# A change to a kernel

A Trainium2 kernel in raw Bass. Each change is traced through the code before it is run; then its result is given, and at the end why.

## The inputs

From the reference program:

~~~python
D_MODEL = 1024
BATCH = 1
SEQ = 512
DEPTH = 2
DEC_BATCH = 8
DEC_SEQ = 16
PAST_LEN = 128
CHUNK = 64
GROUP_W = D_MODEL // 4
HEAD_DIM = 64
N_HEADS_G = GROUP_W // HEAD_DIM
POOL_WINDOWS = (2, 4, 8, 16)
POOL_GW = GROUP_W // len(POOL_WINDOWS)
POOL_STATE = max(POOL_WINDOWS) - 1
CONV_W = 3
RWKV_DECAY_RANK = 32
RWKV_A_RANK = 32
RWKV_GATE_RANK = 64
RWKV_IN = 3 * GROUP_W + RWKV_DECAY_RANK + RWKV_A_RANK + RWKV_GATE_RANK
RWKV_SPLITS = (GROUP_W, 2 * GROUP_W, 3 * GROUP_W, 3 * GROUP_W + RWKV_DECAY_RANK,
               3 * GROUP_W + RWKV_DECAY_RANK + RWKV_A_RANK)
POOL_IN = GROUP_W
CONV_IN = 3 * GROUP_W
SB_IN = 3 * GROUP_W
PROJ_IN = POOL_IN + RWKV_IN + CONV_IN + SB_IN
PROJ_SPLITS = (POOL_IN, POOL_IN + RWKV_IN, POOL_IN + RWKV_IN + CONV_IN)
D_FF = 256 * ((8 * D_MODEL // 3 + 255) // 256)
Q_BLOCK = 128
RMS_EPS = 1e-6
GN_EPS = 64e-5
kernel_name = 'hybrid_stream_encoder_step'
_drawn_inputs = setup_inputs
def setup_inputs(seed: int = 0) -> dict:
    key = jax.random.key(seed)
    kk = jax.random.split(key, 32)
    L, D, G, H, N = DEPTH, D_MODEL, GROUP_W, N_HEADS_G, HEAD_DIM
    def nrm(i, shape, s):
        return jax.random.normal(kk[i], shape, jnp.float32) * s
    return {
        'x_prompt': nrm(0, (BATCH, SEQ, D), 1.0),
        'x_sample': nrm(1, (DEC_BATCH, DEC_SEQ, D), 1.0),
        'cache_sb_k': nrm(2, (L, DEC_BATCH, PAST_LEN, H, N), 1.0),
        'cache_sb_v': nrm(3, (L, DEC_BATCH, PAST_LEN, H, N), 1.0),
        'state_wkv': nrm(4, (L, DEC_BATCH, H, N, N), 0.5),
        'state_shift': nrm(5, (L, DEC_BATCH, RWKV_IN), 1.0),
        'state_conv': nrm(6, (L, DEC_BATCH, CONV_W - 1, G), 1.0),
        'state_pool': nrm(7, (L, DEC_BATCH, POOL_STATE, G), 1.0),
        'norm_g': 1.0 + nrm(8, (L, 6, D), 0.05),
        'ffn_w_gate': nrm(9, (L, 2, D, D_FF), D ** -0.5),
        'ffn_w_up': nrm(10, (L, 2, D, D_FF), D ** -0.5),
        'ffn_w_down': nrm(11, (L, 2, D_FF, D), D_FF ** -0.5),
        'w_in': nrm(12, (L, D, PROJ_IN), D ** -0.5),
        'w_out': nrm(13, (L, D, D), D ** -0.5),
        'pool_w': nrm(14, (L, len(POOL_WINDOWS), POOL_GW, POOL_GW), POOL_GW ** -0.5),
        'pool_scale': 1.0 + nrm(15, (L, G), 0.1),
        'rwkv_mu': jax.random.uniform(kk[16], (L, RWKV_IN), jnp.float32),
        'rwkv_w0': jax.random.uniform(kk[17], (L, G), jnp.float32, -6.0, -1.0),
        'rwkv_w2': nrm(18, (L, RWKV_DECAY_RANK, G), 0.1),
        'rwkv_a0': nrm(19, (L, G), 0.1),
        'rwkv_a2': nrm(20, (L, RWKV_A_RANK, G), 0.1),
        'rwkv_g2': nrm(21, (L, RWKV_GATE_RANK, G), RWKV_GATE_RANK ** -0.5),
        'rwkv_k_k': 1.0 + nrm(22, (L, G), 0.1),
        'rwkv_k_a': 1.0 + nrm(23, (L, G), 0.1),
        'rwkv_r_k': nrm(24, (L, H, N), 0.1),
        'rwkv_ln_w': 1.0 + nrm(25, (L, G), 0.05),
        'rwkv_ln_b': nrm(26, (L, G), 0.02),
        'conv_w': nrm(27, (L, CONV_W, G), CONV_W ** -0.5),
    }
def setup_inputs(seed=0):
    import zlib
    import numpy as np
    out = dict(_drawn_inputs(seed))
    spreads = {}
    factors = {'rwkv_ln_w': 3.159, 'rwkv_ln_b': 7.579}
    for name, (base, spread) in spreads.items():
        noise = np.random.default_rng([zlib.crc32(name.encode()), seed]).standard_normal(out[name].shape)
        drawn = base * np.exp(spread * noise) if base else spread * noise
        out[name] = __import__('jax').numpy.asarray(drawn.astype(out[name].dtype))
    for name, factor in factors.items():
        out[name] = (out[name] * factor).astype(out[name].dtype)
    return out
~~~

## The kernel

This version passes the check below. Parts that the changes do not touch are left out, as marked.

~~~python
import math
from contextlib import ExitStack
import concourse.bass as bass
from concourse import mybir
from concourse.alu_op_type import AluOpType as ALU
F32 = mybir.dt.float32
F32R = mybir.dt.float32r
ACT = mybir.ActivationFunctionType
P = 128
DEPTH, D, TP, NSTR, TS, PAST = 2, 1024, 512, 8, 16, 128
T = TP + NSTR * TS
TT = T // P
# ... lines 13 to 47 left out
NHALF = T // 2
KHALF = DC // 2
# ... lines 50 to 133 left out
def build(nc, io):
    es = ExitStack()
    with es:
        sems = {}
        def sem(name):
            name = STEP_OF[name][0] if name in STEP_OF else name
            if name not in sems:
                sems[name] = es.enter_context(nc.semaphore(name))
            return sems[name]
# ... lines 143 to 196 left out
        TS_ = sb("token_sums", [P, 3, KHALF, 2, NHALF], F32R, scope)
# ... lines 198 to 275 left out
        PS = es.enter_context(nc.psum_tensor("ps", [P, 8, 512], F32))
# ... lines 277 to 297 left out
        SECOND, FIRST, THIRD = range(3)
# ... lines 299 to 311 left out
        TBANKS = PS[:, 4:8, 0:NHALF]
# ... lines 313 to 512 left out
        def _(pool):
            def low(b, n=SLOTS, later=0):
                s, u = b % NSLOT, b // NSLOT
                pool.wait_ge(sem(f"hi_ready{s}"), u + 1 + later)
                nc.gpsimd.tensor_tensor(WLO[s][:, 0:n], RAW[s][:, 0:n], WHI[s][:, 0:n].bitcast(F32), ALU.subtract).then_inc(sem(f"lo_ready{s}"), 1)
# ... lines 518 to 531 left out
            def low_half(s, part):
                return nc.gpsimd.tensor_tensor(WLO[s][:, part], RAW[s][:, part], WHI[s][:, part].bitcast(F32), ALU.subtract)
            def sums_low(n, i, c):
# ... lines 535 to 540 left out
                nc.gpsimd.tensor_tensor(WLO[up][:], RAW[up][:], WHI[up][:].bitcast(F32), ALU.subtract).then_inc(sem(f"lo_ready{up}"), 1)
                pool.wait_ge(sem("fourth_high"), k)
                nc.gpsimd.tensor_tensor(XLO[:, X4], XRAW[:, X4], XHI[:, X4].bitcast(F32), ALU.subtract).then_inc(sem("fourth_low"), 1)
# ... lines 544 to 581 left out
        def _(act):
# ... lines 583 to 605 left out
                if i == 0:
                    act.wait_ge(sem("y_added"), adds_before(e + 1))
                else:
                    act.wait_ge(sem(f"late_added{g}"), late_count(e, i - 1))
                A(SCR[:, 0, GROUPS[g]], (YM if e % 3 == 1 else Y)[:, m, GROUPS[g]], ACT.Square).then_inc(sem(f"late_squares{g}"), 1)
            def last_squares(e, g):
                n = len(late_tiles(e))
                if g == 0:
                    act.wait_ge(sem("first_group"), first_groups(e, n))
                else:
                    after_use(tile_end(e, DC - 1))
                act.wait_ge(sem(f"late_added{g}"), late_count(e, n - 1))
                A(SCR[:, 0, GROUPS[g]], psetg(1, g), ACT.Square).then_inc(sem(f"y7_squares{g}"), 1)
            def last_copy(e):
                A((YM if e % 3 == 1 else Y)[:, DC - 1, GROUPS[1]], psetg(1, 1), ACT.Copy).then_inc(sem("y7_copied"), 1)
            def post_root(e, g):
                half = e % 3 != 1
                act.wait_ge(sem(f"norm_sums{g}"), 2 * e + 2)
                A(GCOLS[g], POST_SUMS[g], ACT.Sqrt, bias=EPSC[:, 1:2] if half else EPSC[:, 0:1], scale=(4.0 if half else 1.0) / D).then_inc(sem(f"norm_root{g}"), 1)
            def pre_root(p, g):
                act.wait_ge(sem(f"norm_sums{g}"), 2 * p + 1)
                A(GCOLS[g], PRE_SUMS[g], ACT.Sqrt, bias=EPSC[:, 0:1], scale=1.0 / D).then_inc(sem(f"norm_root{g}"), 1)
            def cross(p):
                e = p - 1
                if p:
                    late = late_tiles(e)
                    for i in range(len(late)):
                        late_squares(e, i, 0)
                        if i == 0 and p % 3 == 2:
                            round_weights(first_block(p))
                    last_squares(e, 0)
                    post_root(e, 0)
                    late_squares(e, 0, 1)
                if p == 3 * DEPTH:
                    last_squares(e, 1)
                    last_copy(e)
                    post_root(e, 1)
                    return
                b0 = first_block(p)
                if p % 3 != 2:
                    round_weights(b0)
                if p == 0:
                    round_weights(b0 + 1)
                    act.wait_ge(sem("vec_ready"), 1)
                if p == 3:
                    act.wait_ge(sem("vec_ready"), 2)
                rounds = {2: 1, 5: 2} if p else {1: 2}
                for k in range(DC):
                    x_high(p, 0, k)
                    if p and k == 1:
                        for i in range(1, len(late)):
                            late_squares(e, i, 1)
                    if p and k == 4:
                        last_squares(e, 1)
                        last_copy(e)
                    if k in rounds:
                        round_weights(b0 + rounds[k])
                for k in range(5):
                    x_square(p, 0, k)
                    if p and k == 1:
                        post_root(e, 1)
                round_weights(b0 + 3)
                for k in range(DC):
                    x_high(p, 1, k)
                    if k < 3:
                        x_square(p, 0, 5 + k)
                    x_square(p, 1, k)
                pre_root(p, 0)
                pre_root(p, 1)
            def y_square(e, m):
                act.wait_ge(sem("y_copied"), copies_before(e) + m + 1)
                if m >= 2:
                    act.wait_ge(sem("y_added"), adds_before(e) + m - 1)
                A(SGB if m else ACC[:], (YM if e % 3 == 1 else Y)[:, m, :], ACT.Square).then_inc(sem("y_squares"), 1)
            def silu(n, j):
                act.wait_ge(sem("gate_scaled"), n * FT + j + 1)
                A(SGB, SGB, ACT.Silu).then_inc(sem("silu"), 1)
            def base_second(n, l, f):
                act.wait_ge(sem("up_scaled"), n * FT + 2)
                for c in range(KHALF):
# ... lines 686 to 698 stand in the diff
                act.wait_ge(sem("gate_scaled"), i * 2 + (n * FT + c + 1))
                A(two_banks(c, A_), two_banks(c, A_), ACT.Silu).then_inc(sem("silu"), 1)
            def first_kept(n, i, c):
                act.wait_ge(sem("p1_in"), pair_count(n, i, c) + 1)
                A(P1S[:], bank(c, A_), ACT.Copy).then_inc(sem("p1_kept"), 1)
            def sums_high(n, i, c, first=False):
                k, (ug, uu) = pair_count(n, i, c) + 1, pair_blocks(n, i, c)
                gate, up = weight_slots(n, c)
                act.wait_ge(sem(f"raw_loaded{up}"), uu * 16)
                act.wait_ge(sem("up_scaled"), i * 2 + (n * FT + c - 1))
                A(weight_bank(c, B_), RAW[up][:, FRONT], ACT.Copy).then_inc(sem("a21_copied"), 1)
                act.wait_ge(sem(f"raw_loaded{gate}"), ug * 16)
                A(WHI[gate][:], RAW[gate][:], ACT.Copy).then_inc(sem(f"hi_ready{gate}"), 1)
                act.wait_ge(sem("third_weights"), k)
                A(WHI[up][:], RAW[up][:], ACT.Copy).then_inc(sem(f"hi_ready{up}"), 1)
                act.wait_ge(sem("second_weights"), k)
                if not first:
                    act.wait_ge(sem("p5_in"), k - 1)
                A(XHI[:, X1], weight_bank(c, B_), ACT.Copy).then_inc(sem("extra_highs"), 1)
                if not first:
                    act.wait_ge(sem("p6_in"), k - 1)
                A(XHI[:, X2], weight_bank(c, D_), ACT.Copy).then_inc(sem("extra_highs"), 1)
                act.wait_ge(sem("fourth_weights"), k)
                A(XHI[:, X4], XRAW[:, X4], ACT.Copy).then_inc(sem("fourth_high"), 1)
            def row_high(n, r):
                act.wait_ge(sem("hidden"), n * FT + r + 1)
                A(hidden_high(r), HU[:, r, :], ACT.Copy).then_inc(sem("hidden_hi"), 1)
            def ffn(l, f):
                n, b0, e, i0 = l * 2 + f, ffn_block(l, f), l * 3 + 2 * f, WINO_FROM // 2
                round_weights(b0 + 4)
                silu(n, 0)
                round_weights(b0 + 5)
                base_second(n, l, f)
                silu(n, 1)
                round_weights(b0 + 6)
                token_highs(n)
                round_weights(b0 + 7)
                silu(n, 2)
                sums_high(n, i0, 0, True)
                silu(n, 3)
                fourth_high(n, l, f)
                first_kept(n, i0, 0)
                sums_high(n, i0, 1)
                with act.Fori(i0, FT // 2 - 1) as i:
                    for c in (1, 2):
                        pair_silu(n, i, c - 1)
                        first_kept(n, i, c)
                        sums_high(n, i, c + 1)
                i, w = FT // 2 - 1, (n + 1) * WINO
                pair_silu(n, i, 0)
                first_kept(n, i, 1)
                act.wait_ge(sem("p6_in"), w)
                for r in range(4):
                    row_high(n, r)
                round_down(l, f, 0)
                act.wait_ge(sem("p5_in"), w)
                for r in range(4, 8):
                    row_high(n, r)
                round_down(l, f, 1)
                act.wait_ge(sem("p7_in"), w)
                for r in range(8, HI_TURNED):
                    row_high(n, r)
                pair_silu(n, i, 1)
                act.wait_ge(sem("p3_in"), w)
                for r in range(HI_TURNED, FT):
                    if r == 17:
                        round_down(l, f, 2)
                    row_high(n, r)
                for m in range(6):
                    for q in (range(3, 8), (8,))[m] if m < 2 else range(3 * m + 3, 3 * m + 6):
                        round_down(l, f, q)
                    y_square(e, m)
                for q in range(21, 24):
                    round_down(l, f, q)
            act.wait_ge(sem("zeroed"), 1)
            for l in range(DEPTH):
                for name, (r, n) in VEC.items():
                    src = io["norm_g" if name == "norm_g" else ("rwkv_" + name if name not in ("pool_scale", "conv_w") else name)][l]
                    if name in ("norm_g", "conv_w"):
                        src = src.rearrange("s (c p) -> s c p", p=P).rearrange("s c p -> (s c) p")
# ... lines 779 to 960 left out
        def _(dve):
# ... lines 962 to 984 left out
            def cross(p):
# ... lines 986 to 1012 left out
                    if ks[0] == 0:
                        dve.wait_ge(sem(f"norm_spread{g}"), 2 * e + 2)
                    if ks[0] == 0 and g == 1:
                        dve.wait_ge(sem("y7_copied"), p)
                    fence()
                    for n, k in enumerate(ks):
                        spread_y(g, k, n)
                    fence()
                    for n, k in enumerate(ks):
                        add_x(g, k, n)
                def h_low(g, k):
                    c = DC - 1 - k
                    dve.wait_ge(sem(f"h_hi{g}"), p * DC + k + 1)
                    V.scalar_tensor_tensor(out=H[:, c, 1, GROUPS[g]], in0=XT[:, c, GROUPS[g]], scalar=vec(l1, "norm_g", 2 * s1 * DC + c),
                                           in1=H[:, c, 0, GROUPS[g]].bitcast(F32), op0=ALU.mult, op1=ALU.subtract).then_inc(sem(f"h_ready{g}"), 1)
                def pre_rstd(g):
                    dve.wait_ge(sem(f"norm_root{g}"), 2 * p + 1)
                    diagonal(g).then_inc(sem(f"norm_diag{g}"), 1)
                def rstd_kept(g):
                    dve.wait_ge(sem(f"norm_spread{g}"), 2 * p + 1)
                    V.tensor_copy(ACC[:, GROUPS[g]].rearrange("p (i n) -> p i n", n=P), PRE_SPREAD[g])
                if p:
                    n = len(late_tiles(e))
                    for i in range(n):
                        late(i, 0)
                    dve.wait_ge(sem("y7_squares0"), e + 1)
                    V.tensor_copy(Yb[:, DC - 1, GROUPS[0]], psetg(1, 0))
                    post_rstd(0)
                    late(0, 1)
                if p == 3 * DEPTH:
                    for ks in ((0, 1), (2, 3), (4, 5), (6, 7)):
                        x_chunks(0, ks)
                    post_rstd(1)
                    dve.wait_ge(sem("norm_spread1"), 2 * e + 2)
                    dve.wait_ge(sem("y7_copied"), p)
                    for k in range(DC):
                        c = DC - 1 - k
                        V.scalar_tensor_tensor(out=Yb[:, c, GROUPS[1]], in0=Yb[:, c, GROUPS[1]], scalar=vec(l0, "norm_g", (2 * s0 + 1) * DC + c),
                                               in1=POST_SPREAD[1], op0=ALU.mult, op1=ALU.mult).then_inc(sem("last_terms"), 1)
                    dve.wait_ge(sem("rows_in"), TT)
                    for h, b in enumerate(ROW_BANKS[PT]):
                        V.tensor_copy(IO[:, PT, h * 512:(h + 1) * 512], PS[:, b, :])
                    fence().then_inc(sem("sample_rows"), 1)
                    return
                x_chunks(0, (0,))
                x_chunks(0, (1,))
                if p:
                    for i in range(1, n):
                        late(i, 1)
                for k in (2, 4, 6):
                    x_chunks(0, (k, k + 1))
                for k in range(3):
                    h_low(0, k)
                if p:
                    post_rstd(1)
                for k in (0, 2, 4, 6):
                    x_chunks(1, (k, k + 1))
                for k in range(3, DC):
                    h_low(0, k)
                for k in range(DC):
                    h_low(1, k)
                pre_rstd(0)
                pre_rstd(1)
                rstd_kept(0)
                rstd_kept(1)
                fence()
            def gate_up(n, b0, j):
                for k, (dst, name) in enumerate(((SGB, "gate_scaled"), (HB, "up_scaled"))):
                    after_use(b0 + 2 * j + k)
                    V.tensor_tensor(dst, pset(2 * (j % 2) + k), ACC[:], ALU.mult).then_inc(sem(name), 1)
                fence()
            def gated(n, j):
                dve.wait_ge(sem("silu"), n * FT + j + 1)
                V.tensor_tensor(HU[:, j, :], HB, SGB, ALU.mult)
                fence().then_inc(sem("hidden"), 1)
            def token_sums(n, l, f):
                g = [vec(l, "norm_g", 4 * f * DC + c) for c in range(DC)]
                dve.wait_ge(sem("token_base"), n + 1)
                for c in range(KHALF):
                    V.scalar_tensor_tensor(out=TURNED_RAW[:, FIRST, c, 1, :], in0=XT[:, c, EARLY], scalar=g[c], in1=TBANKS[:, c], op0=ALU.mult, op1=ALU.subtract)
# ... lines 1093 to 1109 stand in the diff
                fence().then_inc(sem("token_lows"), 1)
            def fourth_low(n):
                dve.wait_ge(sem("token_fourth_high"), n + 1)
                V.tensor_tensor(H[:, FRONT, 1, LATE], T4RAW[:], H[:, FRONT, 0, LATE].bitcast(F32), ALU.subtract)
                fence().then_inc(sem("token_fourth_low"), 1)
            def pair_gated(n, i, c):
                dve.wait_ge(sem("silu"), i * 2 + (n * FT + c + 1))
                V.tensor_tensor(by_half(HU[:, i * 2 + c, :]), two_banks(c, A_), by_half(HB), ALU.mult)
                fence().then_inc(sem("hidden"), 1)
            def weight_sums(n, i, c):
                k, (ug, uu) = pair_count(n, i, c) + 1, pair_blocks(n, i, c)
                gate, up = weight_slots(n, c)
                dve.wait_ge(sem("a21_copied"), k)
                dve.wait_ge(sem(f"raw_loaded{gate}"), ug * 16)
                V.tensor_tensor(RAW[up][:, FRONT], RAW[gate][:, FRONT], weight_bank(c, B_), ALU.subtract)
                fence()
                V.scalar_tensor_tensor(out=weight_bank(c, B_), in0=weight_bank(c, B_), scalar=-1.0, in1=RAW[up][:, REAR], op0=ALU.mult, op1=ALU.subtract)
                fence().then_inc(sem("third_weights"), 1)
                V.scalar_tensor_tensor(out=weight_bank(c, D_), in0=weight_bank(c, B_), scalar=-1.0, in1=RAW[gate][:, FRONT], op0=ALU.mult, op1=ALU.subtract)
                fence().then_inc(sem("second_weights"), 1)
            def extra_lows(n, i, c):
                k = pair_count(n, i, c) * 2
                for x, b in ((X1, B_), (X2, D_)):
                    dve.wait_ge(sem("extra_highs"), k + x + 1)
                    V.tensor_tensor(XLO[:, x], weight_bank(c, b), XHI[:, x].bitcast(F32), ALU.subtract).then_inc(sem("extra_lows"), 1)
            def fourth_weights(n, i, c):
                V.tensor_tensor(XRAW[:, X4], RAW[weight_slots(n, c)[0]][:, REAR], weight_bank(c, D_), ALU.subtract)
                fence().then_inc(sem("fourth_weights"), 1)
            def row_low(n, r):
                dve.wait_ge(sem("hidden_hi"), n * FT + r + 1)
                V.tensor_tensor(HLO[:, r, :], HU[:, r, :], hidden_high(r).bitcast(F32), ALU.subtract)
                fence().then_inc(sem("hidden_split"), 1)
            def row_lows(n, rows):
                for r in rows:
                    row_low(n, r)
            def second_sum(n, i, c):
                k = pair_count(n, i, c) + 1
                dve.wait_ge(sem("p6_in"), k)
                dve.wait_ge(sem("p1_kept"), k)
                V.tensor_tensor(U2S[:], bank(c, B_), P1S[:], ALU.add).then_inc(sem("u2_kept"), 1)
            def third_sum(n, i, c):
                k = pair_count(n, i, c) + 1
                dve.wait_ge(sem("p7_in"), k)
                V.tensor_tensor(U3S[:], bank(c, B_), P1S[:], ALU.add)
                fence()
                V.tensor_tensor(bank(c, B_), bank(c, C_), U3S[:], ALU.add).then_inc(sem("c22_made"), 1)
            def up_out(n, i, c):
                dve.wait_ge(sem(f"block_used{weight_slots(n, c)[1]}"), pair_blocks(n, i, c)[1])
                V.tensor_tensor(bank(c, D_), bank(c, D_), U3S[:], ALU.add)
                fence()
                V.tensor_tensor(by_half(HB), two_banks(c, D_), by_half(ACC[:]), ALU.mult)
                fence().then_inc(sem("up_scaled"), 1)
            def gate_sum(n, i, c):
                dve.wait_ge(sem("p3_in"), pair_count(n, i, c) + 1)
                V.tensor_tensor(bank(c, C_), bank(c, C_), U2S[:], ALU.add)
            def gate_out(n, i, c):
                fence()
                dve.wait_ge(sem(f"block_used{weight_slots(n, c)[0]}"), pair_blocks(n, i, c)[0])
                V.tensor_tensor(two_banks(c, A_), two_banks(c, A_), by_half(ACC[:]), ALU.mult)
                fence().then_inc(sem("gate_scaled"), 1)
            def pair_evac(n, i, c, first=False):
                second_sum(n, i, c)
                if first:
                    fourth_low(n)
                else:
                    pair_gated(n, i, c - 1)
                weight_sums(n, i, c + 1)
                third_sum(n, i, c)
                extra_lows(n, i, c + 1)
                up_out(n, i, c)
                gate_sum(n, i, c)
                fourth_weights(n, i, c + 1)
                gate_out(n, i, c)
            def ffn(l, f):
                n, b0, i0 = l * 2 + f, ffn_block(l, f), WINO_FROM // 2
                gate_up(n, b0, 0)
                gated(n, 0)
                gate_up(n, b0, 1)
                token_sums(n, l, f)
                gate_up(n, b0, 2)
                gated(n, 2)
# ... lines 1191 to 1194 left out
                gated(n, 3)
# ... lines 1196 to 1234 left out
            for l in range(DEPTH):
# ... lines 1236 to 1250 left out
                def token_shift(t):
                    c = W_RWKV[t] - GC
                    xp, xs = XS[:, c, 0:TP], XS[:, c, TP:T].rearrange("p (b t) -> p b t", b=NSTR)
                    V.tensor_tensor(xp, RWP[:, c, 0:TP], RWP[:, c, 1:1 + TP], ALU.subtract)
                    V.tensor_tensor(xs, RWS[:, c, :, 0:TS], RWS[:, c, :, 1:1 + TS], ALU.subtract)
# ... lines 1256 to 1300 left out
                V.tensor_tensor(CSP[:], CS[:], CSP[:], ALU.subtract)
# ... lines 1302 to 1363 left out
                for g in range(GC):
# ... lines 1365 to 1373 left out
                    for e in range(2):
                        pr = slice(64 * e, 64 * e + 64)
                        sp_, ss_ = bufs[e]
                        V.scalar_tensor_tensor(out=DIF[pr, g, 0:TP], in0=sp_[pr, POOL_ST:], scalar=IW[pr, g:g + 1], in1=PBP[pr, g, POOL_ST:], op0=ALU.mult, op1=ALU.subtract)
                        V.scalar_tensor_tensor(out=DIF[pr, g, TP:T].rearrange("p (b t) -> p b t", b=NSTR), in0=ss_[pr, :, POOL_ST:], scalar=IW[pr, g:g + 1], in1=PBS[pr, g, :, POOL_ST:], op0=ALU.mult, op1=ALU.subtract)
# ... lines 1379 to 1383 left out
                    V.tensor_tensor(DIF[:, g, 0:16], DIF[:, g, 0:16], PBP[:, g, POOL_ST:POOL_ST + 16], ALU.subtract)
# ... lines 1385 to 1426 left out
                for u in range(UNITS):
# ... lines 1428 to 1439 left out
                    if u == UNITS - 5:
                        dve.wait_ge(sem("conv_hi"), nth(l, "conv_hi"))
                        V.tensor_tensor(H[:, 4:6, 1, :], CV[:, 4:6, :], H[:, 4:6, 0, :].bitcast(F32), ALU.subtract)
                    if u == UNITS - 2:
                        dve.wait_ge(sem("pool_hi"), nth(l, "pool_hi"))
                        V.tensor_tensor(H[:, 0:2, 1, :], CV[:, 2:4, :], H[:, 0:2, 0, :].bitcast(F32), ALU.subtract)
# ... lines 1446 to 1448 left out
                V.tensor_tensor(attn_rows(1, 1), PROMPT_OUT[1], attn_rows(1, 0).bitcast(F32), ALU.subtract)
# ... lines 1450 to 1453 left out
                V.tensor_tensor(H[:, 6:8, 1, TP:T], SAMPLE_OUT, H[:, 6:8, 0, TP:T].bitcast(F32), ALU.subtract)
                dve.wait_ge(sem("attn_hi"), nth(l, "attn_hi"))
                V.tensor_tensor(attn_rows(0, 1), PROMPT_OUT[0], attn_rows(0, 0).bitcast(F32), ALU.subtract)
                fence().then_inc(sem("attn_split"), 1)
                dve.wait_ge(sem("masks_loaded"), (l + 1) * 16)
                def intra(p, k, within):
                    lanes = PAIRS[p]
                    if k < len(lanes):
# ... lines 1462 to 1474 left out
                        V.tensor_tensor(X[:, a], every_head(EYE), X[:, a], ALU.subtract)
                        fence().then_inc(sem(f"inv_ready{a}"), 1)
                        V.tensor_tensor(XTR[:, slot], every_head(EYE), XTR[:, slot], ALU.subtract).then_inc(sem(f"xt_ready{a}"), 1)
# ... lines 1478 to 1494 left out
                    for a, t in lanes:
                        if v + 1 < LEVELS[p]:
                            dve.wait_ge(sem(f"x_update_in{a}"), lane_count(l, p, a, PROMPT_LEVELS - 1, SAMPLE_LEVELS - 1) + v + 1)
                            V.tensor_tensor(X[:, a].rearrange("p j n -> p (j n)"), X[:, a].rearrange("p j n -> p (j n)"), PS[:, 4 + 2 * a, G:2 * G], ALU.subtract).then_inc(sem(f"inv_ready{a}"), 1)
                        dve.wait_ge(sem(f"xt_update_in{a}"), lane_count(l, p, a, PROMPT_LEVELS, SAMPLE_LEVELS) + v + 1)
                        xt = XTR[:, t % 4].rearrange("p j n -> p (j n)")
                        V.tensor_tensor(xt, xt, PS[:, 5 + 2 * a, 0:G], ALU.subtract).then_inc(sem(f"xt_ready{a}"), 1)
# ... lines 1502 to 1569 left out
                for ts, done in zip(PARTS, ("yr_hi", "sample_yr_hi")):
                    dve.wait_ge(sem(done), nth(l, done))
                    V.tensor_tensor(H[:, 2:4, 1, ts], SCR[:, :, ts], H[:, 2:4, 0, ts].bitcast(F32), ALU.subtract)
# ... lines 1573 to 1578 left out
        def _(pe):
# ... lines 1580 to 1599 left out
            def token_sums(out, g, bufs):
# ... lines 1601 to 1604 left out
            def post_sums(e, g):
                pe.wait_ge(sem(f"y7_squares{g}"), e + 1)
                token_sums(POST_SUMS[g], g, (ACC, SGB)).then_inc(sem(f"norm_sums{g}"), 1)
# ... lines 1608 to 1610 left out
            def pre_sums(p, g):
                pe.wait_ge(sem(f"squares_summed{g}"), (p + 1) * (DC - 1))
                token_sums(PRE_SUMS[g], g, (ACC,)).then_inc(sem(f"norm_sums{g}"), 1)
# ... lines 1614 to 1694 left out
            def summed_pair(n, i, c):
# ... lines 1696 to 1702 left out
                half_product(bank(c, B_), XHI[:, X2], XLO[:, X2], TS_[:, SECOND]).then_inc(sem("p6_in"), 1)
                half_product(bank(c, C_), XHI[:, X1], XLO[:, X1], TS_[:, FIRST]).then_inc(sem("p5_in"), 1)
                pe.wait_ge(sem(f"lo_ready{up}"), uu)
                pe.wait_ge(sem("u2_kept"), k)
                half_product(bank(c, B_), WHI[up][:, FRONT], WLO[up][:, FRONT], TS_[:, THIRD], first=False).then_inc(sem("p7_in"), 1)
# ... lines 1708 to 1716 left out
            def ffn(l, f):
                n, e, b0 = l * 2 + f, l * 3 + 2 * f, ffn_block(l, f)
                for j in range(2, WINO_FROM):
                    pe.wait_ge(sem("gate_scaled"), n * FT + j - 1)
                    pe.wait_ge(sem("up_scaled"), n * FT + j - 1)
                    if j == 3:
                        pe.wait_ge(sem("token_banks_read"), n + 1)
# ... lines 1724 to 2309 left out
~~~

## The check

Each version is built for the chip and then run in the instruction-level simulator with its race detector on. The run must end, and the outputs must be finite and agree with the reference within bounds. A version can fail by a data race, a semaphore race, a deadlock, NaN or inf, wrong values, a read of memory that it has not written, or a refusal by the build. The simulator fills memory that was never written with NaN and refuses most reads of bytes that still belong to an earlier tile. The race detector takes semaphore waits and drains, with what follows from them, as order. Queue order serves between TensorE's matmuls and transposes, except in the row-tile case below; on another engine it does not order a compute instruction's write after an earlier compute instruction's read, whatever the distance. It also counts as data races, when nothing orders them, two engines on one PSUM bank and 32-partition quadrant, reads included; two matmuls from different row tiles of one tiling mode into one bank and quadrant; and two Pool instructions in which different Q7 cores both read or both write the same 16 partitions, the cores being counted from each operand's start partition. A wait on an engine's compute instruction covers its earlier compute instructions. Most reads of SBUF or PSUM bytes last written under another tensor's name are refused, padding included.

## Change 1, to the kernel above

~~~diff
--- before.py
+++ after.py
@@ -686,13 +686,14 @@
                     end = A(TBANKS[:, c], XT[:, c, LATE], ACT.Copy, scale=vec(l, "norm_g", 4 * f * DC + c))
                 end.then_inc(sem("token_base"), 1)
             def token_highs(n):
-                act.wait_ge(sem("token_sums"), 3 * n + 1)
+                act.wait_ge(sem("token_sums"), 4 * n + 1)
                 A(TS_[:, FIRST, :, 0, :], TURNED_RAW[:, FIRST, :, 1, :], ACT.Copy).then_inc(sem("token_highs"), 1)
-                act.wait_ge(sem("token_sums"), 3 * n + 2)
+                act.wait_ge(sem("token_sums"), 4 * n + 2)
                 A(TS_[:, THIRD, :, 0, :], TBANKS, ACT.Copy).then_inc(sem("token_highs"), 1)
+                act.wait_ge(sem("token_sums"), 4 * n + 3)
                 A(TS_[:, SECOND, :, 0, :], TURNED_RAW[:, SECOND, :, 1, :], ACT.Copy).then_inc(sem("token_highs"), 1)
             def fourth_high(n, l, f):
-                act.wait_ge(sem("token_sums"), 3 * n + 3)
+                act.wait_ge(sem("token_sums"), 4 * n + 4)
                 after_use(ffn_block(l, f) + 7)
                 A(H[:, FRONT, 0, LATE], T4RAW[:], ACT.Copy).then_inc(sem("token_fourth_high"), 1)
             def pair_silu(n, i, c):
@@ -1093,17 +1094,17 @@
                 fence().then_inc(sem("token_sums"), 1)
                 for c in range(KHALF):
                     V.scalar_tensor_tensor(out=TBANKS[:, c], in0=XT[:, KHALF + c, LATE], scalar=g[KHALF + c], in1=TBANKS[:, c], op0=ALU.mult, op1=ALU.subtract)
-                fence()
+                fence().then_inc(sem("token_sums"), 1)
                 for c in range(KHALF):
                     V.scalar_tensor_tensor(out=TURNED_RAW[:, SECOND, c, 1, :], in0=XT[:, c, EARLY], scalar=g[c], in1=TBANKS[:, c], op0=ALU.mult, op1=ALU.add)
                 fence().then_inc(sem("token_sums"), 1)
+                dve.wait_ge(sem("token_highs"), 3 * n + 2)
+                V.tensor_tensor(TS_[:, THIRD, :, 1, :], TBANKS, TS_[:, THIRD, :, 0, :].bitcast(F32), ALU.subtract)
+                fence().then_inc(sem("token_banks_read"), 1)
                 gated(n, 1)
                 for c in range(KHALF):
                     V.scalar_tensor_tensor(out=T4RAW[:, c, :], in0=XT[:, KHALF + c, EARLY], scalar=g[KHALF + c], in1=TURNED_RAW[:, SECOND, c, 1, :], op0=ALU.mult, op1=ALU.subtract)
                 fence().then_inc(sem("token_sums"), 1)
-                dve.wait_ge(sem("token_highs"), 3 * n + 2)
-                V.tensor_tensor(TS_[:, THIRD, :, 1, :], TBANKS, TS_[:, THIRD, :, 0, :].bitcast(F32), ALU.subtract)
-                fence().then_inc(sem("token_banks_read"), 1)
                 V.tensor_tensor(TS_[:, FIRST, :, 1, :], TURNED_RAW[:, FIRST, :, 1, :], TS_[:, FIRST, :, 0, :].bitcast(F32), ALU.subtract)
                 dve.wait_ge(sem("token_highs"), 3 * n + 3)
                 V.tensor_tensor(TS_[:, SECOND, :, 1, :], TURNED_RAW[:, SECOND, :, 1, :], TS_[:, SECOND, :, 0, :].bitcast(F32), ALU.subtract)
~~~

### Trace

1. Hunks in order.
 - Hunk 1 (`token_highs`, `fourth_high`, on ScalarE): the waits on `token_sums` become 4n+1, 4n+2, 4n+3 and 4n+4. A new wait splits the THIRD copy (PSUM `TBANKS`) from the SECOND copy (SBUF `TURNED_RAW`).
 - Hunk 2 (`token_sums`, on VectorE): the fence after the `TBANKS` rewrite gains an increment of `token_sums`. The wait on `token_highs` 3n+2, the THIRD low and `token_banks_read` move ahead of `gated(n, 1)`.

2. Do the counts agree? VectorE now increments `token_sums` after four places: the FIRST loop, the `TBANKS` loop, the SECOND loop and the `T4RAW` loop.
 - For n = 0 these bring 1, 2, 3, 4; for n = 1, 5 to 8; for n = 3 (DEPTH 2, two FFNs each), 13 to 16.
 - The waits for n = 3 are 13, 14, 15, 16. They match, and one engine raises the values in order.
 - `token_highs` still gains 3 per n, so 3n+2 means that the THIRD copy is done.

3. Can the earlier wait on `token_highs` 3n+2 hang? ScalarE's order in `ffn` is `silu(n, 0)`, `round_weights(b0 + 5)`, `base_second`, `silu(n, 1)`, `round_weights(b0 + 6)`, `token_highs(n)`.
 - `silu(n, 1)` needs `gate_scaled` n*FT+2, which `gate_up(n, b0, 1)` gives before `token_sums`.
 - The THIRD copy needs 4n+2, raised before VectorE's wait. Nothing printed ahead of it on ScalarE needs `hidden` from `gated(n, 1)`; `row_high` comes much later.
 - The body of `round_weights` is left out, but it stood before `token_highs` already. No cycle shows.

4. Does the moved THIRD low have its data? It reads `TBANKS` and `TS_[:, THIRD, :, 0, :]`. The first was written before a fence, the second by ScalarE, covered by `dve.wait_ge(sem("token_highs"), 3 * n + 2)`. It has one PSUM input and one SBUF input, and the Trainium skill's PSUM page allows a VectorE instruction one tensor input from PSUM. It is legal.

5. Who touches `TBANKS` once `token_sums` reaches 4n+2? `TBANKS = PS[:, 4:8, 0:NHALF]` with NHALF = 320 is 1280 bytes in each of banks 4, 5, 6 and 7, over all 128 partitions.
 - VectorE goes straight on to `V.scalar_tensor_tensor(out=TURNED_RAW[:, SECOND, c, 1, :], ..., in1=TBANKS[:, c], ...)` for c = 0 to 3. It reads bank 4, then 5, 6, 7.
 - ScalarE, released by `act.wait_ge(sem("token_sums"), 4 * n + 2)`, issues `A(TS_[:, THIRD, :, 0, :], TBANKS, ACT.Copy)`, which reads the same four banks.

6. Does a line order those two reads?
 - ScalarE after VectorE: the increment that follows the SECOND loop makes 4n+3. ScalarE waits for 4n+3 only after its THIRD copy, so that wait comes too late. Formerly the copy waited for 3n+2, which was the increment after the SECOND loop.
 - VectorE after ScalarE: the wait on `token_highs` 3n+2 stands after the SECOND loop and its fence. It covers the THIRD low, not the SECOND reads.
 - The two reads are therefore concurrent in each of the four FFNs. The PSUM page states that two engines on one bank and quadrant collide, reads against reads included, and the check counts it so.

7. Would timing keep them apart? For n = 0, ScalarE's FIRST copy (1280 elements) runs while VectorE does the four `TBANKS` rewrites, so ScalarE is likely to be at its wait when 4n+2 arrives. VectorE's c = 0 read of bank 4 then begins beside ScalarE's read of bank 4. The missing order does not depend on that overlap.

8. Other places. `TURNED_RAW[:, SECOND]` is read by ScalarE after 4n+3, behind the fence that follows its writes. `T4RAW` is read after 4n+4, behind its fence. The earlier `token_banks_read` releases TensorE at j = 3 after the fence that follows the THIRD low, and by then ScalarE's copy is complete through `token_highs`. These close.

9. Weighing: counts, progress and data values hold. The one fault found is the unordered pair of reads of banks 4 to 7 by VectorE's SECOND loop and ScalarE's THIRD copy. It is met first at n = 0 and repeats in every FFN. The forecast is a data race report of the PSUM bank kind.

Verdict before the run: it fails with a data race (chance of passing: 4 in 100).

### Result

The version failed with a data race.

~~~text
PsumBankConflict: PSUM bank conflict (core 0): DVE READ(ps) and the earlier Activation READ(ps) both use PSUM bank 4, partitions 0-31, and nothing orders them: the earlier instruction is Activation instruction #71 and engine DVE is only synchronized with Activation instructions through #67.
Prior Instruction I-1880 : ACT Activation wait:S[token_sums]>=2 out=[dt.float32r@token_sums_set+5120:[[7680, 128], [640, 4], [1, 320]]] in=[dt.float32@ps_set+2048:[[4096, 128], [512, 4], [1, 320]], 0, 1, 0] func=ActivationFunctionType.Copy  update:S[token_highs]++1
Current Instruction I-4062 : DVE TensorScalarPtr out=[dt.float32@token_sums_raw_set+320:[[7680, 128], [1, 320]]] in=[dt.float32@xT_set:[[5120, 128], [1, 320]], dt.float32@layer_vecs0_set:[[77, 128], [1, 1]], dt.float32@ps_set+2048:[[4096, 128], [1, 320]]] op0=AluOpType.mult reverse0=False op1=AluOpType.add reverse1=False apply_transpose=False is_tensor_scalar_addr=False is_scalar_tensor_tensor=True is_tensor_tensor_scan=False negate_second_output=False 
~~~

## Trying a fix

Step 6 found it: DVE I-4062 is the SECOND loop's c = 0 read of bank 4; Activation I-1880, instruction #71, is the THIRD copy behind `token_sums` >= 2. DVE follows Activation only through #67. Waiting for `token_highs` 3n+2 before that loop orders both reads.

~~~diff
--- before.py
+++ after.py
@@ -1096,8 +1096,8 @@
                     V.scalar_tensor_tensor(out=TBANKS[:, c], in0=XT[:, KHALF + c, LATE], scalar=g[KHALF + c], in1=TBANKS[:, c], op0=ALU.mult, op1=ALU.subtract)
                 fence().then_inc(sem("token_sums"), 1)
+                dve.wait_ge(sem("token_highs"), 3 * n + 2)
                 for c in range(KHALF):
                     V.scalar_tensor_tensor(out=TURNED_RAW[:, SECOND, c, 1, :], in0=XT[:, c, EARLY], scalar=g[c], in1=TBANKS[:, c], op0=ALU.mult, op1=ALU.add)
                 fence().then_inc(sem("token_sums"), 1)
-                dve.wait_ge(sem("token_highs"), 3 * n + 2)
                 V.tensor_tensor(TS_[:, THIRD, :, 1, :], TBANKS, TS_[:, THIRD, :, 0, :].bitcast(F32), ALU.subtract)
                 fence().then_inc(sem("token_banks_read"), 1)
~~~

ScalarE finishes the THIRD copy before VectorE reads banks 4 to 7 again; the THIRD low stays covered. The copy needs only 4n+2, raised before the moved wait, so no cycle appears, and no count changes. The early copy and early `token_banks_read` remain. The small remaining risk lies in left-out `round_weights` or TensorE lines, where the first fault may have hidden another. Chance of passing: 91 in 100.

The patched version passed the check.

The run confirms that the moved wait orders the reads of banks 4 to 7, and that the doubt left open over the unprinted `round_weights` and TensorE lines brought no second report; the patched version was not run on a chip. It cures the fault. It gives up the overlap of the SECOND loop with the THIRD copy, and keeps the early copy and the early `token_banks_read`. The printed lines show no other place to mend.

## Why change 1 failed

The deciding rule is in the check and in the Trainium skill's PSUM page: two engines on one bank and quadrant collide, reads included. Before the change, the THIRD copy waited for 3n+2, then the increment after the SECOND loop, so VectorE's reads were finished.

That page measures ScalarE-read with VectorE-read raising an error and returning wrong data, so a chip is exposed whenever the reads overlap; not run there.

The trace in hindsight. Steps 5 and 6 decided it, and both hold. Recounted: `token_sums` 1 to 4 for n = 0 and 13 to 16 for n = 3; 320 columns are 1280 bytes; four chunks make 1280 elements. Step 3 rested partly on the unprinted body of `round_weights`; the patched version, which keeps these waits on ScalarE, ends, so that doubt closes for it. Step 7's timing overlap was not measured.

To carry over. When a semaphore increment is moved ahead of a loop to release another engine earlier, list the PSUM banks that loop still reads or writes: where the released engine reads or writes one of them in the same quadrant, the two accesses need an order between them, from a wait or from what follows from waits, even when both are reads.
